# A change to a kernel

A Trainium2 kernel in raw Bass. Each change is traced through the code before it is run; then its result is given, and at the end why.

## The inputs

From the reference program:

~~~python
D_MODEL = 1024
BATCH = 1
SEQ = 512
DEPTH = 1
GRID_W = 64
N_Q_HEADS = 16
N_KV_HEADS = 4
HEAD_DIM = 64
ROPE_THETA = 10000.0
Q_BLOCK = 128
SSD_EXPAND = 2
D_INNER = SSD_EXPAND * D_MODEL
SSD_HEAD_DIM = 64
N_SSD_HEADS = D_INNER // SSD_HEAD_DIM
N_SSD_GROUPS = 4
D_STATE = 128
D_CONV = 5
CHUNK = 128
D_FF = 4 * D_MODEL
EPS = 1e-6
ATTN_Q_DIM = N_Q_HEADS * HEAD_DIM
ATTN_KV_DIM = N_KV_HEADS * HEAD_DIM
CONV_DIM = D_INNER + 2 * N_SSD_GROUPS * D_STATE
D_IN_PROJ = ATTN_Q_DIM + 2 * ATTN_KV_DIM + CONV_DIM + D_INNER + 2 * N_SSD_HEADS + 2 * D_MODEL
DEPTH_2 = 2
N_A = max(1, DEPTH_2 // 2)
N_B = DEPTH_2 - N_A
D_RNN = 1280
RNN_BLOCKS = 10
RNN_BW = D_RNN // RNN_BLOCKS
CONV_WIDTH = 4
LRU_C = 8.0
N_HEADS = 8
QK_NOPE = 128
QK_ROPE = 64
V_DIM = 128
KV_RANK = 256
Q_RANK = 384
ATTN_SCALE = (QK_NOPE + QK_ROPE) ** -0.5
_drawn_inputs = setup_inputs
def setup_inputs(seed=0):
    out = dict(first_inputs(seed))
    for name, value in second_inputs(seed + 1).items():
        if name != "x":
            out[name + "_2"] = value
    return out
def setup_inputs(seed=0):
    import zlib
    import numpy as np
    out = dict(_drawn_inputs(seed))
    spreads = {}
    factors = {'norm1_w': 8.0,
     'norm2_w': 5.822,
     'q_norm_w': 8.0,
     'k_norm_w': 8.0,
     'conv_b': 8.0,
     'ssd_D': 8.0,
     'ssd_norm_w': 8.0,
     'norm_a_2': 4.027,
     'b_rg_2': 8.0,
     'b_ig_2': 8.0,
     'norm_kv_2': 8.0,
     'kv_norm_2': 8.0,
     'norm_b_2': 8.0,
     'q_norm_2': 8.0,
     'final_norm_2': 2.839}
    for name, (base, spread) in spreads.items():
        noise = np.random.default_rng([zlib.crc32(name.encode()), seed]).standard_normal(out[name].shape)
        drawn = base * np.exp(spread * noise) if base else spread * noise
        out[name] = __import__('jax').numpy.asarray(drawn.astype(out[name].dtype))
    for name, factor in factors.items():
        out[name] = (out[name] * factor).astype(out[name].dtype)
    return out
~~~

## The kernel

This version passes the check below. Parts that the changes do not touch are left out, as marked.

~~~python
from contextlib import ExitStack
import concourse.bass as bass
from concourse import mybir
F32 = mybir.dt.float32
F32R = mybir.dt.float32r
BF16 = mybir.dt.bfloat16
ALU = mybir.AluOpType
ACT = mybir.ActivationFunctionType
AX = mybir.AxisListType.X
P = 128
D_MODEL, SEQ = 1024, 512
N_Q, N_KV, HD = 16, 4, 64
D_INNER, N_GROUPS, D_STATE, N_SSD = 2048, 4, 128, 32
D_FF = 4096
D_RNN, RNN_BLOCKS = 1280, 10
N_HEADS, QK_NOPE, QK_ROPE, V_DIM, KV_RANK, Q_RANK = 8, 128, 64, 128, 256, 384
# ... lines 17 to 19 left out
KT = D_MODEL // P
FOLDED = 2 * N_SSD
# ... lines 22 to 34 left out
CKT, CQT = KV_RANK // P, Q_RANK // P
VHEADS = 4
BPS = 4
SLAB = BPS * P
RAW_RING, RING = 4, 7
POOL_TURN = RAW_RING * RING
AHEAD = RING - 1
_PRM = [("norm1", KT), ("norm2", KT), ("qn", 1), ("kn", 1), ("cw", 5 * 24), ("cb", 24), ("ssdD", PAIRS),
        ("ssdn", PAIRS), ("na", KT), ("cw2", 4 * RT), ("cb2", RT), ("brg", RT), ("big", RT), ("lam", RT),
        ("nkv", KT), ("kvn", CKT), ("nb", KT), ("qn2", CQT), ("fin", KT), ("bada", 6 * KT), ("c", KT)]
# ... lines 45 to 51 left out
QK_AT = {name: j for j, name in enumerate(QK)}
# ... lines 53 to 56 left out
SCALE2 = (QK_NOPE + QK_ROPE) ** -0.5
# ... lines 58 to 92 left out
def plan():
    order, tiles, at = [], {}, 0
    def tile(name, blocks, advance=True):
        nonlocal at
        tiles[name] = (len(tiles), at, blocks)
        if advance:
            at += blocks
            order.append((name, blocks))
    def fill_slab():
        nonlocal at
        if at % BPS:
            order.append(("pad", BPS - at % BPS))
            at += BPS - at % BPS
    def values_of(g):
        fill_slab()
        for c in range(NCH):
            tile(("vh", g, c), VHEADS * CKT, advance=(c == NCH - 1))
    def pair_of(e, half):
        nonlocal at
        for i in range(len(PRODUCTS)):
            tiles[("sp", e, half, i)] = (len(tiles), at, BPS)
            at += BPS
        for block in QUARTERS:
            order.append((("aq", e, half, *block), BPS))
# ... lines 117 to 158 left out
    for t in range(CKT):
        tile(("ck", t), KT)
    tile(("kr",), KT)
    for t in range(CQT):
        tile(("cq", t), KT)
    values_of(0)
    tile(("kn", 0), CKT)
# ... lines 166 to 169 left out
    for h in range(1, N_HEADS):
        if h % 2 == 0:
            tile(("qr", h // 2), CQT)
        tile(("kn", h), CKT)
# ... lines 174 to 181 left out
    return tiles, order, at // BPS
TILES, ORDER, N_SLABS = plan()
# ... lines 184 to 211 left out
CONV_AT = {n: q for q, n in enumerate(CONV)}
# ... lines 213 to 215 left out
NORMS = ([("n1", KT), ("ssd", PAIRS)] + [(name, 1) for name in QK] + [("n2", KT), ("na", KT), ("nkv", KT), ("ckv", CKT), ("cq", CQT), ("fin", KT)])
NORM_AT, STAT_AT, _n = {}, {}, 0
for _j, (_name, _w) in enumerate(NORMS):
# ... lines 219 to 221 left out
ROOT_AT = {name: j for j, name in enumerate(TOKEN_NORMS)}
POOLED = {"ssd": PAIRS - 1, "n2": KT - 1, "na": KT - 1, "nkv": KT - 1, "ckv": CKT, "cq": CQT, "fin": KT - 2}
# ... lines 224 to 248 left out
def slab_of(name):
    return TILES[name][1] // BPS
RAW_OF, SUM_OF, RAW_FREE, _q = {}, {}, [], 0
for _i, _pair in enumerate([*PAIRS_OF_HIDDEN, None]):
    _q0 = slab_of(("sp", *_pair, 0)) if _pair else N_SLABS
    for _q in range(_q, _q0):
        RAW_OF[_q] = len(RAW_FREE)
        RAW_FREE.append(_q + 1)
    if _pair:
        for _j, _what in enumerate(PRODUCTS):
            if _what in WEIGHT_SUMS:
                SUM_OF[_q0 + _j] = (WEIGHT_SUMS.index(_what), len(WEIGHT_SUMS) * _i + WEIGHT_SUMS.index(_what) + 1)
            else:
                RAW_OF[_q0 + _j] = len(RAW_FREE) + _what
# ... lines 263 to 267 left out
for _name in TILES:
    _, _at, _b = TILES[_name]
    for _s in range(_at // BPS, (_at + _b - 1) // BPS + 1):
# ... lines 271 to 277 left out
    def settle(self, behind=0):
        self.eng.wait_ge(self.sem, self.n - behind)
def build(nc, d):
    with ExitStack() as ctx:
# ... lines 282 to 294 left out
        raw = [sb(f"w_raw{b}", [P, SLAB]) for b in range(RAW_RING)]
        whi = [sb(f"w_hi{b}", [P, SLAB], F32R) for b in range(RING)]
# ... lines 297 to 333 left out
        with Arena():
            ga_early = sb("gates_early", [P, N_EARLY, SEQ])
            fold = ga_early[:, N_EARLY - 1, 0:FOLDED]
# ... lines 337 to 386 left out
        with Arena():
            rope2 = (rs_ssd, rstd)
            turned_q = std
            ckH, ckL = sb("ckv_hi", [P, CKT, SEQ], F32R), sb("ckv_lo", [P, CKT, SEQ], F32R)
            cqH, cqL = sb("cq_hi", [P, CQT, SEQ], F32R), sb("cq_lo", [P, CQT, SEQ], F32R)
            krHL, krH = sb("krope_hi_over_lo", [P, SEQ], F32R), sb("krope_hi", [QK_ROPE + 1, SEQ], F32R)
            qrHH = [sb(f"qrope_hi_twice{b}", [P, SEQ], F32R) for b in range(2)]
            qrL = [sb(f"qrope_lo{b}", [QK_ROPE + 1, SEQ], F32R) for b in range(2)]
# ... lines 395 to 397 left out
            rstd_kv, gate_x3 = (sb(n, [P, SEQ]) for n in ("rstd_kv", "gate_third"))
# ... lines 399 to 405 left out
        M, S, OP = bank[3:5], bank[5:7], bank[7]
# ... lines 407 to 424 left out
        w_in = [sem(f"slab_in{b}") for b in range(RAW_RING)]
        hi_done, lo_done = sem("slab_hi"), sem("slab_lo")
        gemm_done = sem("tile_done")
# ... lines 428 to 440 left out
        rdyA, rdyB, rdyC, rdyY, rdyK, rdyX = (sem(f"ready_{n}") for n in "ABCYKX")
# ... lines 442 to 474 left out
        def wait_tile(eng, name):
            eng.wait_ge(gemm_done, TILES[name][0] + 1)
# ... lines 477 to 479 left out
        def gb(name):
            return bank[BANK_OF[name][0]]
        def inc_evac(ins, name):
            ins.then_inc(evac[BANK_OF[name][0]], 1)
# ... lines 484 to 502 left out
        def _(sp):
# ... lines 504 to 508 left out
            for p in range(KT):
                sp.dma_start(piece[p][:, :, :], d["ada"][p].rearrange("p (k n) -> p k n", k=2)).then_inc(ada_in[p], 16)
                if p == KT // 2:
                    sp.dma_start(raw[0][:, :], d["ws"][0]).then_inc(w_in[0], 16)
            for s in range(1, RAW_RING):
                sp.dma_start(raw[s][:, :], d["ws"][s]).then_inc(w_in[s], 16)
            sp.dma_start(tbc[:, :], d["tb"].partition_broadcast(P)).then_inc(s_rates, 16)
            whole = (RAW_OF[slab_of(("sp", *PAIRS_OF_HIDDEN[0], 0))] + RAW_RING) // RAW_RING * RAW_RING
            with sp.Fori(RAW_RING, whole, RAW_RING) as s0:
                for b in range(RAW_RING):
                    sp.wait_ge(lo_done, s0 + (b - RAW_RING + 1))
                    sp.dma_start(raw[b][:, :], d["ws"][bass.ds(s0 + b, 1)].rearrange("o p n -> (o p) n"))\
                        .then_inc(w_in[b], 16)
            for s in range(whole, N_RAW):
                sp.wait_ge(lo_done, RAW_FREE[s - RAW_RING])
                sp.dma_start(raw[s % RAW_RING][:, :], d["ws"][s]).then_inc(w_in[s % RAW_RING], 16)
# ... lines 525 to 532 left out
        def _(pool):
            def fill_attention():
                parts = [(r32(kH[g][HD:HD + 1, :]), 1.0) for g in range(N_KV)]
                for n, (part, value) in enumerate(parts):
# ... lines 537 to 549 left out
            squares = {}
            for i in range(1, PAIRS - 1):
                squares.setdefault(slab_of((between(i + 1) or [("so", N_GROUPS - 1, 0)])[0]) + (AHEAD + 1 if i + 1 in LATE_ROUND else 4), []).append(("ssd", i))
            for norm, kind in (("n2", "wo"), ("na", "m2"), ("nkv", "oa"), ("fin", "ob")):
                for m in range(1, POOLED[norm]):
                    tile = (kind, EIGHTHS - 1, m) if kind == "m2" else (kind, 1, m) if kind == "oa" else (kind, m)
                    squares.setdefault(min((TILES[tile][1] + TILES[tile][2] - 1) // BPS + RING, N_SLABS), []).append((norm, m))
            for norm, kind in (("ckv", "ck"), ("cq", "cq")):
                for i in range(1, POOLED[norm]):
                    squares.setdefault(slab_of((kind, i)) + RING, []).append((norm, i))
# ... lines 560 to 562 left out
                pool.wait_ge(swapped, j + 1)
                if j:
                    pool.wait_ge(rope_done, j)
                nc.gpsimd.tensor_tensor(t[3][:, :], t[j % 2][:, :], rope1[:, 0, :], ALU.mult).then_inc(rot_step, 1)
                nc.gpsimd.tensor_tensor(t[2][:, :], t[2][:, :], rope1[:, 1, :], ALU.mult).then_inc(rot_step, 1)
            def mask_exponents(i):
                for dd in range(2):
                    half, sign = Dm[:, 2 * dd:2 * dd + 2, :].rearrange("p r (c l) -> p (r c) l", c=NCH), 1 - 2 * dd
                    pool.wait_ge(raw_exp, 2 * i + dd + 1)
                    nc.gpsimd.affine_select(half, half, pattern=[[0, 2 * NCH], [sign, P]], compare_op=ALU.is_ge, fill=-1e30,
                                            base=0, channel_multiplier=-sign).then_inc(exp_masked, 1)
            def add_chunks(h):
                probs, out, at = probs_of(h), sq[h % 2], ADDED_AT + (NCH - 1) * h
                if h == 0:
                    pool.wait_ge(stat_mm, SUM_AT[QK[-1]])
                pool.wait_ge(exp_done, NCH * h + 2)
                if h >= 2:
                    pool.wait_ge(sums_taken, SCANNED + h - 1)
                nc.gpsimd.tensor_tensor(out[:, :], probs[:, 0, :], probs[:, 1, :], ALU.add).then_inc(chunks_added, 1)
                for c in range(2, NCH):
                    pool.wait_ge(exp_done, NCH * h + c + 1)
                    pool.wait_ge(chunks_added, at + c - 1)
                    nc.gpsimd.tensor_tensor(out[:, :], out[:, :], probs[:, c, :], ALU.add).then_inc(chunks_added, 1)
            last_ahead = slab_of(("gs", 0)) + AHEAD
            summed = {last_ahead - 3: range(0, 2), last_ahead - 1: range(2, 4), last_ahead + 1: range(4, N_Q)}
            masked_at = {}
            for i in range(PAIRS):
                masked_at.setdefault(slab_of(between(i)[0]) + AHEAD + 1, []).append(i)
            turns = {}
            for name in QK[:-1]:
# ... lines 593 to 599 stand in the diff
            def low(n, done):
                b = n % RING
                full = w_sum[SUM_OF[n][0]] if n in SUM_OF else raw[RAW_OF[n] % RAW_RING]
                pool.wait_ge(hi_done, done)
# ... lines 604 to 612 stand in the diff
                for i in masked_at.get(s, ()):
                    mask_exponents(i)
                for norm, k in squares.get(s, ()):
                    add_square(norm, k)
                for h in summed.get(s, ()):
                    add_chunks(h)
                    if h == 5:
                        rotate(QK[-1])
                if s == fill_at:
                    pool.wait_ge(lo_done, s)
                    pool.wait_ge(rdyB, PAIRS)
                    fill_attention()
                turns_of_ring = (end - s) // POOL_TURN
                if turns_of_ring > 1 and s not in mlp:
                    with pool.Fori(s, s + turns_of_ring * POOL_TURN, POOL_TURN) as s0:
                        for j in range(POOL_TURN):
                            low(s + j, s0 + (j + 1))
                    s += turns_of_ring * POOL_TURN
                for n in range(s, end):
                    if n in folded:
                        fold_low(n)
                    else:
                        low(n, n + 1)
            for norm, k in squares.get(N_SLABS, ()):
                add_square(norm, k)
        @block.scalar
        def _(act):
            a = Steps(act, a_step)
            A = nc.scalar.activation
            state = {"hi": 0}
            def hi_upto(s):
                while state["hi"] <= min(s, N_SLABS - 1):
# ... lines 645 to 648 left out
                    else:
                        full = raw[RAW_OF[n] % RAW_RING]
                        act.wait_ge(w_in[RAW_OF[n] % RAW_RING], 16 * (RAW_OF[n] // RAW_RING + 1))
# ... lines 652 to 654 left out
                    elif n >= RING:
                        act.wait_ge(gemm_done, LAST_TILE.get(n - RING, 0) + 1)
                    A(whi[n % RING][:, :], full[:, :], ACT.Copy).then_inc(hi_done, 1)
# ... lines 658 to 709 left out
            def gate_early(name):
                tile_in(name)
                inc_evac(A(ga_early[:, name[1], :], gb(name)[:, :], ACT.Tanh, scale=0.5), name)
# ... lines 713 to 718 left out
            inc_evac(A(dtF, gb(("dt",))[:, :], ACT.Copy), ("dt",))
# ... lines 720 to 808 left out
            def qk_copy(name):
# ... lines 810 to 814 left out
                inc_evac(A(t[j % 2][:, :], gb(name)[:, :], ACT.Copy, scale=col(name[0] + "n")), name)
# ... lines 816 to 827 left out
            for n, name in enumerate(QK):
# ... lines 829 to 841 left out
                if n == KVT:
                    for c in range(NCH):
# ... lines 844 to 846 left out
                        inc_evac(A(vv[:, c, :, :], gb(("v", c))[:, 0:N_KV * HD].rearrange("p (g d) -> p g d", g=N_KV),
# ... lines 848 to 924 left out
            for m in range(KT):
                if m >= 2:
                    act.wait_ge(mrg, m - 1)
                if m >= N_EARLY:
                    tile_in(("ga", m))
                    inc_evac(A(t[m % 2][:, :], gb(("ga", m))[:, :], ACT.Tanh, scale=0.5), ("ga", m))
                tile_in(("gs", m))
                inc_evac(A(t[2 + m % 2][:, :], gb(("gs", m))[:, :], ACT.Tanh, scale=0.5), ("gs", m))
# ... lines 933 to 958 left out
            def hidden_tile(m):
# ... lines 960 to 963 left out
                inc_evac(A(t[2 + m % 2][:, :], gb(name)[:, :], ACT.Relu), name)
# ... lines 965 to 971 left out
            def hidden_pair(i, e, half):
                for n, (made, done, src, out) in enumerate(((down_made, 0, lower, 1), (up_made, ONCE, upper, 0)), PLAIN + 2 * i):
# ... lines 974 to 989 left out
            for i, (e, half) in enumerate(PAIRS_OF_HIDDEN):
# ... lines 991 to 1019 left out
            def gates(n):
# ... lines 1021 to 1025 left out
                inc_evac(A(t[2][:, :], gb(("rg", n))[:, :], ACT.Tanh, scale=0.5, bias=hbr[:, n:n + 1]), ("rg", n))
# ... lines 1027 to 1029 left out
                inc_evac(A(t[4 + n % 2][:, :], gb(("ig", n))[:, :], ACT.Tanh, scale=0.5,
# ... lines 1031 to 1091 left out
            for k in range(KT):
                if k == 3:
                    root("nkv", 1.0 / D_MODEL)
                if k == 6:
                    keep_rows("nkv", rstd_kv)
                A(bH[:, k, :], xF[:, k, :], ACT.Copy, scale=col("nb", k)).then_inc(hiB, 1)
            def latent(norm, kind, tiles, n0):
                for i in range(tiles):
# ... lines 1100 to 1102 left out
                    if norm == "cq" and i < CKT:
                        act.wait_ge(ck_x, i + 1)
                    inc_evac(A(ckf[:, i, :], gb((kind, i))[:, :], ACT.Copy), (kind, i))
            latent("ckv", "ck", CKT, 0)
            hi_upto(slab_of(("cq", 0)) + AHEAD)
            root("ckv", 1.0 / KV_RANK)
            hi_upto(slab_of(("cq", 1)) + AHEAD)
            for i in range(CKT):
                act.wait_ge(ck_x, i + 1)
                A(ckH[:, i, :], t[i % 2][:, :], ACT.Copy).then_inc(hiK, 1)
            latent("cq", "cq", CQT, CKT)
            hi_upto(slab_of(("vh", 0, 0)) + AHEAD)
            root("cq", 1.0 / Q_RANK)
# ... lines 1116 to 1121 left out
            def values_in(g):
                for c in range(NCH):
                    name = ("vh", g, c)
                    tile_in(name)
                    inc_evac(A(vm[:, c, :, :], gb(name)[:, :], ACT.Copy), name)
# ... lines 1127 to 1135 left out
            def exponentials(h):
                b = h % 2
                for n, c in enumerate(BY_SIZE, NCH * h):
# ... lines 1139 to 1149 left out
            for i in range(CQT):
                act.wait_ge(ck_x, CKT + i + 1)
# ... lines 1152 to 1158 left out
            for rows in (slice(0, QK_ROPE), slice(QK_ROPE, P)):
                A(qrHH[0][rows, :], t[0][0:QK_ROPE, :], ACT.Copy).then_inc(tap_done, 1)
# ... lines 1161 to 1184 left out
            hi_upto(N_SLABS - 1)
# ... lines 1186 to 1198 left out
        def _(pe):
            mm = nc.tensor.matmul
            def start(name):
                b, used = BANK_OF[name]
                if used:
                    pe.wait_ge(evac[b], used)
                elif b == 2:
                    pe.wait_ge(ck_x, CKT + CQT)
            def weights(name):
                _, at, blocks = TILES[name]
                for n in range(at, at + blocks):
                    if n == at or n % BPS == 0:
                        pe.wait_ge(lo_done, n // BPS + 1)
                    yield n // BPS % RING, (n % BPS) * P
# ... lines 1213 to 1216 left out
            def rounded_of(made):
                for low, high in ((rdyA, hiA), (rdyB, hiB), (rdyC, hiC), (rdyK, hiK), (rdyX, hiX), (rdyY, hiY)):
                    if made is low:
                        return high
            def feature_tile(name, hi, lo, ready=None, mid=None, late=None):
                start(name)
                blocks = TILES[name][2]
                for k, (b, o) in enumerate(weights(name)):
                    if ready:
                        made, n = ready(k) if callable(ready) else (ready[0], ready[1] + k + 1)
                        pe.wait_ge(rounded_of(made), n)
                        mm(gb(name)[:, :], whi[b][:, o:o + P], hi(k), start=(k == 0), stop=False)
                        mm(gb(name)[:, :], wlo[b][:, o:o + P], hi(k), start=False, stop=False)
                        pe.wait_ge(made, n)
                        ins = mm(gb(name)[:, :], whi[b][:, o:o + P], lo(k), start=False, stop=(k == blocks - 1))
                    else:
                        ins = split_mm(gb(name)[:, :], whi[b][:, o:o + P], wlo[b][:, o:o + P], hi(k), lo(k), k == 0,
                                       k == blocks - 1)
                    if mid and k == blocks // 2 - 1:
                        mid()
                    if late and k == blocks - 3:
                        late()
                ins.then_inc(gemm_done, 1)
            def tile_pair(names, hi, lo, ready, first=0, end=KT):
# ... lines 1241 to 1244 left out
                for k, parts in enumerate(zip(*(weights(name) for name in names))):
# ... lines 1246 to 1251 left out
                    for name, (b, o) in zip(names, parts):
                        mm(gb(name)[:, :], whi[b][:, o:o + P], hi(k), start=(k == 0), stop=False)
                        mm(gb(name)[:, :], wlo[b][:, o:o + P], hi(k), start=False, stop=False)
                    pe.wait_ge(made, n)
                    for name, (b, o) in zip(names, parts):
                        ins = mm(gb(name)[:, :], whi[b][:, o:o + P], lo(k), start=False, stop=(k == blocks - 1))
                        if k == blocks - 1:
                            ins.then_inc(gemm_done, 1)
            def in_a(k):
                return aH[:, k, :]
            def in_a_lo(k):
                return aL[:, k, :]
# ... lines 1264 to 1365 left out
            dt_blocks = enumerate(weights(("dt",)))
            def dt_products(count):
                for _ in range(count):
                    k, (b, o) = next(dt_blocks)
                    pe.wait_ge(rdyA, k + 1)
                    mm(gb(("dt",))[:, :], whi[b][:, o:o + P], in_a(k), start=(k == 0), stop=False)
                    ins = mm(gb(("dt",))[:, :], whi[b][:, o:o + P], in_a_lo(k), start=False, stop=(k == KT - 1))
# ... lines 1373 to 1387 left out
            dt_products(KT - 2).then_inc(gemm_done, 1)
# ... lines 1389 to 1393 left out
            feature_tile(("B", 0), in_a, in_a_lo)
            feature_tile(("C", 0), in_a, in_a_lo)
# ... lines 1396 to 1406 left out
            feature_tile(("xs", 0), in_a, in_a_lo)
            feature_tile(("z", 0), in_a, in_a_lo)
            pe.wait_ge(decb, 1)
            pe.wait_ge(tot_e, 1)
            def mixer_tile(name, mid=None):
                if name[0] != "so":
                    feature_tile(name, in_a, in_a_lo)
                    return
                half = name[1] % 2 * PPG
                feature_tile(name, lambda k: bH[:, half + k, :], lambda k: bL(half + k), (rdyB, PPG * name[1]), mid)
            for i in range(PAIRS):
# ... lines 1418 to 1457 left out
                halves = [slice(hh * HD, (hh + 1) * HD) for hh in range(2)]
                for c in range(NCH):
                    w = slice(c * P, (c + 1) * P)
                    for hh, hp in enumerate(halves):
                        mm(YP[hp, w], XS[2][:, c, hp], Dm[:, hh, w], start=True, stop=False)
                    if c:
                        for hh, hp in enumerate(halves):
                            ins = mm(YP[hp, w], prev[:, 0, c - 1, hp], Ex[:, hh, w], start=False, stop=(c == NCH - 1))
                    if c < NCH - 1:
                        for hh, hp in enumerate(halves):
# ... lines 1468 to 1473 left out
            def value_tiles():
                blk = list(weights(("v", 0)))
                for c in range(NCH):
                    start(("v", c))
                    for k in range(KT):
                        b, o = blk[KVT * k]
                        ins = split_mm(gb(("v", c))[:, 0:W2], aH[:, k, c * P:(c + 1) * P], aL[:, k, c * P:(c + 1) * P],
                                       whi[b][:, o:o + W2], wlo[b][:, o:o + W2], k == 0, k == KT - 1)
                    ins.then_inc(gemm_done, 1)
# ... lines 1483 to 1542 left out
            for n, name in enumerate(QK):
                feature_tile(name, in_a, in_a_lo, mid=lambda: middle_of(n))
# ... lines 1545 to 1553 left out
                if name == ("q", QT - 3):
                    feature_tile(("ga", EARLY_IN_QK[name]), in_a, in_a_lo, mid=lambda: qk_stat(name))
# ... lines 1556 to 1561 left out
            for h in range(N_Q):
                u = h // 2
                if h == 0:
# ... lines 1565 to 1567 left out
                    feature_tile(("ga", EARLY_IN_QK[QK[-1]]), in_a, in_a_lo, mid=lambda: (scores_for_max(1, 1), chunks_of(0, 2, NCH)),
# ... lines 1569 to 1586 left out
            for m in range(KT):
                if m >= N_EARLY:
                    feature_tile(("ga", m), in_a, in_a_lo)
                feature_tile(("gs", m), in_a, in_a_lo, mid=None if m else last_sums)
                if m == 0:
                    turn_inverse(QT - 1)
                feature_tile(("wa", m), in_b, in_b_lo, (rdyB, PAIRS))
# ... lines 1594 to 1596 left out
            for m in range(KT):
                feature_tile(("wo", m), lambda k: cH[:, k, :], lambda k: cL[:, k, :], (rdyC, 0),
# ... lines 1599 to 1609 left out
            def product(name, out, moving, first=False):
                for j, (b, o) in enumerate(weights(name)):
                    both = moving(j)
                    mm(out[:, :].rearrange("p (two n) -> p two n", two=2), whi[b][:, o:o + P], both, start=(first and j == 0), stop=False,
                       skip_group_check=True)
                    ins = mm(out[:, LEFT], wlo[b][:, o:o + P], both[:, 0, :], start=False, stop=(j == BPS - 1), skip_group_check=True)
                ins.then_inc(gemm_done, 1)
# ... lines 1617 to 1641 left out
            tile_pair((("m1", 0), ("m1", 1)), in_a, in_a_lo, lambda k: (rdyA, KT + k + 1))
            for m in range(2, PLAIN):
                feature_tile(("m1", m), in_a, in_a_lo)
            def output_tile(e, m):
                first = hidden_at(e, 0, 0)
                feature_tile(("m2", e, m), lambda k: in_b(first + k), lambda k: in_b_lo(first + k), lambda k: (rdyB, 24 + HIDDEN * (e + 1)))
            for e, m in outputs_of(0, 0):
                output_tile(e, m)
            for i, (pair, outputs) in enumerate(zip(PAIRS_OF_HIDDEN, RUNS)):
                seven_products(i, *pair)
                for e, m in outputs:
                    output_tile(e, m)
            for kind, n in RNN_STEPS:
                if kind == "gates":
                    for w in ("rg", "ig"):
                        feature_tile((w, n), lambda k: xH[n % XB][:, :], lambda k: xL[n % XB][:, :], (rdyX, n))
                elif (kind, n) == ("xb", 0):
                    pe.wait_ge(nfull, 2 * KT)
                    feature_tile((kind, n), in_a, in_a_lo, (rdyA, 2 * KT), mid=lambda: stat("na", KT - 1))
                    rows("na")
                else:
                    feature_tile((kind, n), in_a, in_a_lo)
            def in_y(k):
                return bH[:, k, :] if k < KT else yH[k - KT][:, :]
            def in_y_lo(k):
                return bL(k) if k < KT else yL[k - KT][:, :]
            pe.wait_ge(mod_ready, 2)
            pe.wait_ge(rows_kept, 2)
            for part in range(2):
                k0 = part * RNN_HALF
                for m in range(KT):
                    feature_tile(("oa", part, m), lambda k: in_y(k0 + k), lambda k: in_y_lo(k0 + k),
                                 lambda k: (rdyB, 24 + EIGHTHS * HIDDEN + k0 + k + 1) if k0 + k < KT else (rdyY, k0 + k - KT + 1))
            wait_evac(pe, ("oa", 0, 1))
# ... lines 1676 to 1682 stand in the diff
                    for j in range(CKT):
                        stat("ckv", j)
                elif i >= CQT - 1:
                    pe.wait_ge(ck_x, CKT)
                    for j in range(i - 1 if i == CQT else 0, i):
                        stat("cq", j)
            for i in range(CQT):
                feature_tile(("cq", i), in_b, in_b_lo, (rdyB, 24 + EIGHTHS * HIDDEN + KT), mid=lambda: latent_squares(i))
                if i == 0:
                    rows("ckv")
            def values_tiles(g):
                w4 = VHEADS * V_DIM
                blk = list(weights(("vh", g, 0)))
                for c in range(NCH):
                    start(("vh", g, c))
                    w = slice(c * P, (c + 1) * P)
                    for k in range(CKT):
                        pe.wait_ge(rdyK, k + 1)
                        b, o = blk[VHEADS * k]
                        ins = split_mm(gb(("vh", g, c))[:, :], ckH[:, k, w], ckL[:, k, w],
                                       whi[b][:, o:o + w4], wlo[b][:, o:o + w4], k == 0, k == CKT - 1)
                    ins.then_inc(gemm_done, 1)
                    if (g, c) == (0, 1):
                        latent_squares(CQT)
            def key_tile(h):
                feature_tile(("kn", h), lambda k: ckH[:, k, :], lambda k: ckL[:, k, :])
            def query_rope_tile(u):
                feature_tile(("qr", u), lambda k: cqH[:, k, :], lambda k: cqL[:, k, :], (rdyK, CKT))
            def query_tile(h):
                feature_tile(("qn", h), lambda k: cqH[:, k, :], lambda k: cqL[:, k, :], (rdyK, CKT))
            def scores2(h):
# ... lines 1714 to 1718 left out
                for n, c in enumerate(BY_SIZE):
# ... lines 1720 to 1748 left out
            rows("cq")
            feature_tile(("gh", 0), in_b, in_b_lo)
            query_rope_tile(0)
            query_tile(0)
            feature_tile(("gh", 1), in_b, in_b_lo)
            def output_blocks(m, first, end):
# ... lines 1755 to 1758 left out
                for k in range(first, end):
                    b, o = (at + k) // BPS % RING, (at + k) % BPS * P
                    pe.wait_ge(lo_done, (at + k) // BPS + 1)
                    pe.wait_ge(rdyA, 4 * KT + k + 1)
                    ins = split_mm(gb(name)[:, :], whi[b][:, o:o + P], wlo[b][:, o:o + P], in_a(k), in_a_lo(k), k == 0, k == KT - 1)
                    if k == KT - 1:
                        ins.then_inc(gemm_done, 1)
                    elif m == 0 and (at + k + 1) % BPS == 0:
                        ins.then_inc(slab_used, 1)
            for h in range(N_HEADS):
# ... lines 1769 to 1777 left out
                if h + 2 < N_HEADS:
                    feature_tile(("gh", h + 2), in_b, in_b_lo, mid=lambda: turn_probs(h))
# ... lines 1780 to 1798 left out
            for m in range(3, KT - 2):
                feature_tile(("ob", m), in_a, in_a_lo)
            wait_evac(pe, ("ob", 0))
            def half_tile(name, half, mid):
                w, blocks = token_half(half), TILES[name][2]
                for k, (b, o) in enumerate(weights(name)):
                    ins = split_mm(gb(name)[:, w], whi[b][:, o:o + P], wlo[b][:, o:o + P], in_a(k)[:, w], in_a_lo(k)[:, w],
# ... lines 1806 to 1808 left out
                ins.then_inc(gemm_done, 1)
# ... lines 1810 to 1838 left out
        def _(ve):
# ... lines 1840 to 1848 left out
            V.tensor_tensor(fold, ident[:, 0:FOLDED], ident[:, FOLDED:P], ALU.add).then_inc(vec_prep, 1)
# ... lines 1850 to 1946 left out
            def conv_taps(name):
# ... lines 1948 to 1956 left out
                for n, j in enumerate((0, 1, 3, 4)):
# ... lines 1958 to 1965 left out
                    else:
                        inc_evac(ins, name)
# ... lines 1968 to 1974 left out
            def z_gate(i):
                name = ("z", i)
                ve.wait_ge(z_th, i + 1)
                inc_evac(V.scalar_tensor_tensor(zth[i % 2], zth[i % 2], 1.0, gb(name)[:, :], ALU.add, ALU.mult), name)
# ... lines 1979 to 1984 left out
            halves = [slice(half * NCH // 2, (half + 1) * NCH // 2) for half in range(2)]
            for x in (x_arg, dtT[:, :, :]):
                for c in halves:
                    v(V.tensor_tensor(x[:, c, :], psum[:, c, :], bias[:, c, :], ALU.add))
            for c in halves:
                v.settle(0 if c.start else 1)
                V.scalar_tensor_tensor(dtw[:, c, :], x_arg[:, c, :], -1.0, dtT[:, c, :], ALU.mult, ALU.min).then_inc(sp_x, 1)
            def log1p_by_halves(e, z, z_kept, z2, p, inv):
                def both(op, ready=lambda half: v.settle(1)):
                    for half, c in enumerate(halves):
# ... lines 1995 to 2006 left out
            for c in halves:
# ... lines 2008 to 2010 left out
            for c in halves:
# ... lines 2012 to 2034 left out
            def so_evac(name):
                _, g, m = name
                wait_tile(ve, name)
                if g == 0:
                    inc_evac(V.tensor_copy(xF[:, m, :], gb(name)[:, :]), name)
                else:
                    inc_evac(V.tensor_tensor(xF[:, m, :], xF[:, m, :], gb(name)[:, :], ALU.add), name)
# ... lines 2042 to 2046 left out
            for i in range(PAIRS):
# ... lines 2048 to 2052 left out
                for n, (buf, tab, dd) in enumerate(((XS[0], wS, 0), (XS[1], wS, 1))):
                    h0 = dd * N_SSD + 2 * i
                    ins = V.tensor_tensor(buf[:, :, :].rearrange("p c (h d) -> p c h d", h=2), xt,
# ... lines 2056 to 2234 left out
            for m in range(KT):
# ... lines 2236 to 2246 left out
                inc_evac(V.scalar_tensor_tensor(out[:, :], gate, 1.0, gb(("wa", m))[:, :], ALU.add, ALU.mult),
# ... lines 2248 to 2260 left out
            for m in range(KT):
                name = ("wo", m)
                wait_tile(ve, name)
                inc_evac(V.scalar_tensor_tensor(xF[:, m, :], gb(name)[:, :], modc[:, 2 * KT + m:2 * KT + m + 1],
# ... lines 2265 to 2293 left out
            def first_sums():
                blocks = h2[:, :, :].rearrange("p (j two) n -> p j two n", two=2)
# ... lines 2296 to 2307 left out
            def sums_low(n):
# ... lines 2309 to 2313 left out
                two = slice(2 * g, 2 * g + 2)
                V.tensor_tensor(T_split[:, j, two, 1, :], T_full[:, j, two, :], r32(T_split[:, j, two, 0, :]), ALU.subtract)\
                    .then_inc(t_ready, 1)
            def add_weights(i, part):
                n0 = RAW_OF[slab_of(("sp", *PAIRS_OF_HIDDEN[i], 0))]
                over, under, corner, beside = (raw[(n0 + j) % RAW_RING] for j in range(len(QUARTERS)))
# ... lines 2320 to 2322 left out
                for n in range(n0, n0 + 3) if part == 0 else (n0 + 3,):
                    ve.wait_ge(w_in[n % RAW_RING], 16 * (n // RAW_RING + 1))
# ... lines 2325 to 2349 left out
            def upper_left(i, name):
# ... lines 2351 to 2353 left out
                v(V.tensor_reduce(upper[:, LEFT], UP[:, :].rearrange("p (two n) -> p n two", two=2), AX, ALU.add))
# ... lines 2355 to 2366 left out
            def add_mlp(e, m):
                name = ("m2", e, m)
                wait_tile(ve, name)
                inc_evac(V.scalar_tensor_tensor(xF[:, m, :], gb(name)[:, :], modc[:, 5 * KT + m:5 * KT + m + 1],
# ... lines 2371 to 2397 left out
            for i, ((e, half), outputs) in enumerate(zip(PAIRS_OF_HIDDEN, RUNS)):
# ... lines 2399 to 2410 left out
                for n, (e2, m) in enumerate(outputs):
# ... lines 2412 to 2433 left out
            def conv_taps2(n):
                name, out = ("xb", n), xacc[n % XB]
                ve.wait_ge(c20, n + 1)
                for j in range(3):
# ... lines 2438 to 2443 left out
                    else:
                        inc_evac(ins, name)
# ... lines 2446 to 2463 left out
            def gate_y(n):
# ... lines 2465 to 2468 left out
                inc_evac(V.tensor_tensor(yF[:, :], gb(name)[:, :], xbi[:, n, :], ALU.mult), name)
# ... lines 2470 to 2512 left out
            def add_to_stream(name, m):
                wait_tile(ve, name)
                inc_evac(V.tensor_tensor(xF[:, m, :], xF[:, m, :], gb(name)[:, :], ALU.add), name)
# ... lines 2516 to 2524 left out
            wait_evac(ve, ("oa", 1, KT - 1))
            gain_low("nkv", KT - 1, aL, aH, hiA, 3 * KT, rdyA)
            for k in range(KT):
                if k == 3:
                    inverse("nkv")
                gain_low("nb", k, bL, bH, hiB, 24 + EIGHTHS * HIDDEN + KT, rdyB)
            for part in (krH, *qrL):
                v(V.memset(r32(part[QK_ROPE:QK_ROPE + 1, :]), 0.0))
            def compress(norm, gain, n0, tiles, lo):
                def low(i):
                    ve.wait_ge(hiK, n0 + i + 1)
                    hi = (ckH if lo is ckL else cqH)[:, i, :]
                    V.tensor_tensor(lo[:, i, :], t[i % 2][:, :], r32(hi), ALU.subtract).then_inc(rdyK, 1)
                inverse(norm)
                wait_rows(norm)
                for i in range(tiles):
                    if i >= 2:
                        low(i - 2)
                        ve.wait_ge(rdyK, n0 + i - 1)
                    V.scalar_tensor_tensor(t[i % 2][:, :], ckf[:, i, :], col(gain, i), PST[:, :], ALU.mult, ALU.mult)\
                        .then_inc(ck_x, 1)
                for i in range(max(0, tiles - 2), tiles):
                    low(i)
            R = QK_ROPE
            def turn_halves(rows):
                v.settle()
                v(V.stream_shuffle(turned_q[rows, :], t[1][rows, :], SWAP))
                v.settle()
                return V.tensor_tensor(t[0][rows, :], t[0][rows, :], turned_q[rows, :], ALU.add)
# ... lines 2554 to 2561 stand in the diff
                v.settle()
                v(V.tensor_tensor(t[1][0:R, :], t[2][0:R, :], rope2[1][0:R, :], ALU.mult))
                v(V.tensor_tensor(t[0][0:R, :], t[2][0:R, :], rope2[0][0:R, :], ALU.mult))
                v(turn_halves(slice(0, R)))
                v.settle()
                v(V.tensor_copy(krHL[0:R, :], t[0][0:R, :]))
                v(V.tensor_copy(krH[0:R, :], t[0][0:R, :]))
                v.settle()
                V.tensor_tensor(krHL[R:P, :], t[0][0:R, :], r32(krHL[0:R, :]), ALU.subtract).then_inc(kr_ready, 1)
                ve.wait_ge(kr_ready, 1)
            def rope_products(u):
                name = ("qr", u)
                wait_tile(ve, name)
                v(V.tensor_tensor(t[1][:, :], gb(name)[:, :], rope2[1][:, :], ALU.mult))
                inc_evac(V.tensor_tensor(t[0][:, :], gb(name)[:, :], rope2[0][:, :], ALU.mult), name)
            def rope_queries(u):
                wait_evac(ve, ("qr", u))
                ins = turn_halves(slice(0, P))
                if u:
                    v(ins)
                    v.settle()
                else:
                    ins.then_inc(tap_done, 1)
                    ve.wait_ge(tap_done, FIRST_ROPE + 1)
            for i in range(CKT):
                scale_tile(("ck", i), rstd_kv, lat_scaled)
            compress("ckv", "kvn", 0, CKT, ckL)
            for i in range(CQT):
                scale_tile(("cq", i), rstd_kv, lat_scaled)
                if i == 0:
                    rope_key_in()
            rope_key()
            compress("cq", "qn2", CKT, CQT, cqL)
            def key_low(h):
                b = h % 2
                ve.wait_ge(kn_hi, h + 1)
                inc_evac(V.tensor_tensor(knL[b][:, :], gb(("kn", h))[:, :], r32(knH[b][:, :]), ALU.subtract), ("kn", h))
            def query_low(h):
                b = h % 2
                ve.wait_ge(qn_hi, h + 1)
                inc_evac(V.tensor_tensor(qnL[b][:, :], gb(("qn", h))[:, :], r32(qnH[b][:, :]), ALU.subtract), ("qn", h))
            def query_rope(h):
                b, own, other = h % 2, slice(h % 2 * R, h % 2 * R + R), slice((h + 1) % 2 * R, (h + 1) % 2 * R + R)
# ... lines 2605 to 2611 left out
                V.tensor_tensor(qrL[b][0:R, :], t[0][own, :], r32(qrHH[b][own, :]), ALU.subtract).then_inc(qr_ready, 1)
            def first_query_rope_low():
                ve.wait_ge(tap_done, FIRST_ROPE + 3)
                V.tensor_tensor(qrL[0][0:R, :], t[0][0:R, :], r32(qrHH[0][0:R, :]), ALU.subtract).then_inc(qr_ready, 1)
# ... lines 2616 to 2636 left out
            def gate2(h):
                ve.wait_ge(gh_th, h + 1)
                inc_evac(V.scalar_tensor_tensor(G[h % 3][:, :], G[h % 3][:, :], 1.0, gb(("gh", h))[:, :], ALU.add,
# ... lines 2640 to 2646 left out
            scale_tile(("gh", 0), rstd_kv, gh_scaled)
# ... lines 2648 to 2652 left out
            scale_tile(("gh", 1), rstd_kv, gh_scaled)
            gate2(1)
            for h in range(N_HEADS):
# ... lines 2656 to 2671 left out
                if h + 2 < N_HEADS:
                    scale_tile(("gh", h + 2), rstd_kv, gh_scaled)
# ... lines 2674 to 2678 left out
            def add_half(m, half):
                name, w = ("ob", m), token_half(half)
                ve.wait_ge(gemm_done, TILES[name][0] + 1 + 2 * half)
                inc_evac(V.tensor_tensor(xF[:, m, w], xF[:, m, w], gb(name)[:, w], ALU.add), name)
# ... lines 2683 to 2702 left out
def kernel(x, c, w_ada, b_ada, norm1_w, norm2_w, w_in, q_norm_w, k_norm_w, conv_w, conv_b, A_log, dt_bias, ssd_D,
# ... lines 2704 to 2707 left out
    import numpy as np
    import concourse.bacc as bacc
    from concourse.bass_utils import run_bass_kernel_spmd
    f32 = np.float32
    def arr(a):
        return np.asarray(a, f32)
    w_in, w_in_b, w_in_a = arr(w_in)[0], arr(w_in_b_2)[0], arr(w_in_a_2)[0]
    w_so, w_wa, w_wo = arr(w_ssd_out)[0], arr(w_attn_out)[0], arr(w_o)[0]
    w_m1, w_m2, w_oa, w_ob = arr(w_mlp1)[0], arr(w_mlp2)[0], arr(w_out_a_2)[0], arr(w_out_b_2)[0]
    w_rg, w_ig, w_dkv = arr(w_rg_2)[0], arr(w_ig_2)[0], arr(w_dkv_2)
    w_uk, w_uv, w_uq = arr(w_uk_2), arr(w_uv_2), arr(w_uq_2)[0]
    HR = QK_ROPE // 2
    o_k = N_Q * HD
    o_v = o_k + N_KV * HD
    o_xs = o_v + N_KV * HD
    o_B = o_xs + D_INNER
    o_C = o_B + N_GROUPS * D_STATE
    o_z = o_C + N_GROUPS * D_STATE
    o_dt = o_z + D_INNER
    o_ga = o_dt + 2 * N_SSD
    o_gs = o_ga + D_MODEL
    def cols(w, a, i=0, n=P):
        return w[:, a + n * i:a + n * (i + 1)]
    turn_order = np.arange(QK_ROPE).reshape(2, 2, HR // 2).transpose(1, 0, 2).ravel()
    def matrix(name):
        kind, i = name[0], name[1] if len(name) > 1 else 0
        return {
            "dt": lambda: np.tile(cols(w_in, o_dt, 0, 2 * N_SSD), (1, P // FOLDED)), "B": lambda: cols(w_in, o_B, i),
            "C": lambda: cols(w_in, o_C, i), "xs": lambda: cols(w_in, o_xs, i), "z": lambda: cols(w_in, o_z, i),
            "so": lambda: cols(w_so[PPG * P * i:PPG * P * (i + 1)], 0, name[2]),
            "k": lambda: cols(w_in, o_k, i), "v": lambda: cols(w_in, o_v, 0, N_KV * HD), "q": lambda: cols(w_in, 0, i),
            "ga": lambda: cols(w_in, o_ga, i), "gs": lambda: cols(w_in, o_gs, i), "wa": lambda: cols(w_wa, 0, i),
            "wo": lambda: cols(w_wo, 0, i), "m1": lambda: cols(w_m1, 0, i),
            "aq": lambda: cols(w_m1.reshape(KT // 2, 2, P, D_FF)[:, name[3]].reshape(-1, D_FF), 0, HIDDEN * i + 2 * name[2] + name[4]),
# ... lines 2742 to 2748 stand in the diff
    stream = np.zeros((P, N_RAW * SLAB), f32)
    at = 0
    for name, blocks in ORDER:
        if name != "pad":
            w = matrix(name)
            stream[:, at:at + blocks * P] = w.reshape(-1, P, w.shape[1]).transpose(1, 0, 2).reshape(P, -1)
        at += blocks * P
    stream = np.ascontiguousarray(stream.reshape(P, N_RAW, SLAB).transpose(1, 0, 2))
    def feat(a):
        return arr(a).reshape(-1, P).T
    vectors = {
        "norm1": feat(norm1_w), "norm2": feat(norm2_w), "qn": feat(np.tile(arr(q_norm_w).ravel(), P // HD)),
        "kn": feat(np.tile(arr(k_norm_w).ravel(), P // HD)), "cw": feat(conv_w), "cb": feat(conv_b),
        "ssdD": feat(np.repeat(arr(ssd_D).ravel(), HD)), "ssdn": feat(ssd_norm_w), "na": feat(norm_a_2),
        "cw2": feat(conv_w_2), "cb2": feat(conv_b_2), "brg": feat(b_rg_2), "big": feat(b_ig_2),
        "lam": feat(lru_lambda_2), "nkv": feat(norm_kv_2), "kvn": feat(kv_norm_2), "nb": feat(norm_b_2),
        "qn2": feat(q_norm_2), "fin": feat(final_norm_2), "bada": feat(b_ada), "c": feat(c)}
    prm = np.ascontiguousarray(np.concatenate([vectors[n] for n, _ in _PRM], axis=1))
    r, s = np.arange(P)[:, None], np.arange(P)[None, :]
    blk = (r // HD == s // HD) / HD
    cst = np.concatenate([r == s, r <= s, r >= s, np.ones((P, P)), blk], axis=1).astype(f32)
    cstb = np.concatenate([r == s, np.where(s >= r, 0.0, -1e30), np.where(s <= r, 0.0, -1e30)], axis=1)
    cstb = cstb.astype(ml_dtypes.bfloat16)
    tok = np.arange(SEQ, dtype=f32)
    dim = np.arange(P) % HD
    half = HD // 2
    freq = 10000.0 ** (-2.0 * (dim % half % (half // 2)) / half)
    pos = np.where((dim < half)[:, None], tok[None] // 64, tok[None] % 64)
    ang = (pos.astype(f32) * freq[:, None].astype(f32)).astype(np.float64)
    sign = np.where(dim % half < half // 2, -1.0, 1.0)[:, None]
    rope1 = np.ascontiguousarray(np.stack([np.cos(ang), sign * np.sin(ang)], axis=1).astype(f32))
    dim = np.tile(turn_order, P // QK_ROPE)
    freq = 10000.0 ** (-2.0 * (dim % HR) / QK_ROPE)
    ang = (tok[None] * freq[:, None].astype(f32)).astype(f32).astype(np.float64)
    sign = np.where(dim < HR, 1.0, -1.0)[:, None]
    rope2 = np.ascontiguousarray(np.stack([np.cos(ang), sign * np.sin(ang)]).astype(f32))
# ... lines 2785 to 2788 left out
    inputs = {
        "prm": prm, "cst": cst, "cstb": cstb, "ws": stream, "rope1": rope1, "rope2": rope2,
        "tb": np.ascontiguousarray(np.concatenate([arr(dt_bias).ravel(), arr(A_log).ravel()])),
        "ada": np.ascontiguousarray(np.concatenate([scale_pieces, shift_pieces, later_mods.reshape(-1, P, ADA_W)])),
        "x": np.ascontiguousarray(arr(x)[0].T.reshape(KT, P, SEQ).transpose(1, 0, 2))}
# ... lines 2794 to 2800 left out
    out = np.asarray(res.results[0]["out"]).reshape(D_MODEL, SEQ)
    return np.ascontiguousarray(out.T)[None]
~~~

## The check

Each version is built for the chip and then run in the instruction-level simulator with its race detector on. The run must end, and the outputs must be finite and agree with the reference within bounds. A version can fail by a data race, a semaphore race, a deadlock, NaN or inf, wrong values, a read of memory that it has not written, or a refusal by the build. The simulator fills memory that was never written with NaN and refuses most reads of bytes that still belong to an earlier tile.

## Change 1, to the kernel above

~~~diff
--- before.py
+++ after.py
@@ -593,7 +593,7 @@
                 turns.setdefault(slab_of(name) + RING + (QK_AT[name] <= KVT), []).append(name)
             def fold_low(n):
                 b = n % RING
-                halves = [buf[:, :].rearrange("p (k two f) -> p k two f", two=2, f=FOLDED) for buf in (raw[n % RAW_RING], whi[b])]
+                halves = [buf[:, :].rearrange("p (k two f) -> p k two f", two=2, f=FOLDED) for buf in (raw[RAW_OF[n] % RAW_RING], whi[b])]
                 pool.wait_ge(hi_done, n + 1)
                 nc.gpsimd.tensor_tensor(halves[1][:, :, 1, :], halves[0][:, :, 1, :], r32(halves[1][:, :, 0, :]), ALU.subtract)\
                     .then_inc(lo_done, 1)
@@ -604,9 +604,9 @@
                 nc.gpsimd.tensor_tensor(wlo[b][:, :], full[:, :], r32(whi[b][:, :]), ALU.subtract)\
                     .then_inc(lo_done, 1)
             fill_at = slab_of(("so", N_GROUPS - 1, KT - 1))
-            folded = range(slab_of(("dt",)), slab_of(("dt",)) + KT // BPS)
+            folded = [slab_of(name) + j for name in (("dt",), ("kr",)) for j in range(KT // BPS)]
             mlp = range(slab_of(("sp", *PAIRS_OF_HIDDEN[0], 0)), slab_of(("m2", EIGHTHS - 1, 0)))
-            stops = sorted({0, folded.stop, mlp.start, mlp.stop, fill_at, *summed, *turns, *squares, *masked_at, N_SLABS} - {n for n in (*turns, *squares) if n > N_SLABS})
+            stops = sorted({0, slab_of(("dt",)) + KT // BPS, slab_of(("kr",)), slab_of(("kr",)) + KT // BPS, mlp.start, mlp.stop, fill_at, *summed, *turns, *squares, *masked_at, N_SLABS} - {n for n in (*turns, *squares) if n > N_SLABS})
             for s, end in zip(stops, stops[1:]):
                 for name in turns.get(s, ()):
                     rotate(name)
@@ -1676,7 +1676,11 @@
             feature_tile(("ck", 0), in_a, in_a_lo, (rdyA, 3 * KT), mid=lambda: stat("nkv", KT - 1))
             rows("nkv")
             feature_tile(("ck", 1), in_a, in_a_lo)
-            feature_tile(("kr",), in_a, in_a_lo)
+            start(("kr",))
+            for k, (b, o) in enumerate(weights(("kr",))):
+                mm(gb(("kr",))[:, :], whi[b][:, o:o + P], in_a(k), start=(k == 0), stop=False)
+                ins = mm(gb(("kr",))[:, :], whi[b][:, o:o + P], in_a_lo(k), start=False, stop=(k == KT - 1))
+            ins.then_inc(gemm_done, 1)
             def latent_squares(i):
                 if i == 0:
                     pe.wait_ge(rows_kept, 3)
@@ -2554,8 +2558,11 @@
             def rope_key_in():
                 name = ("kr",)
                 wait_tile(ve, name)
-                inc_evac(V.tensor_tensor(t[2][0:R, :], gb(name)[0:R, :], rstd_kv[0:R, :], ALU.mult), name)
+                v(V.tensor_tensor(t[2][0:R, :], gb(name)[0:R, :], rstd_kv[0:R, :], ALU.mult))
+                inc_evac(V.tensor_tensor(t[1][0:R, :], gb(name)[R:P, :], rstd_kv[R:P, :], ALU.mult), name)
                 wait_evac(ve, name)
+                v.settle()
+                v(V.tensor_tensor(t[2][0:R, :], t[2][0:R, :], t[1][0:R, :], ALU.add))
             def rope_key():
                 ve.wait_ge(rope2_in, 32)
                 ve.wait_ge(rdyK, CKT)
@@ -2742,7 +2749,7 @@
             "m2": lambda: cols(w_m2[HIDDEN * P * i:HIDDEN * P * (i + 1)], 0, name[2]),
             "xb": lambda: cols(w_in_a, 0, i), "gt": lambda: cols(w_in_a, D_RNN, i), "rg": lambda: w_rg[i],
             "ig": lambda: w_ig[i], "oa": lambda: cols(w_oa[D_RNN // 2 * i:D_RNN // 2 * (i + 1)], 0, name[2]), "ck": lambda: cols(w_dkv, 0, i),
-            "kr": lambda: np.pad(w_dkv[:, KV_RANK:][:, turn_order], ((0, 0), (0, P - QK_ROPE))), "cq": lambda: cols(w_in_b, 0, i),
+            "kr": lambda: np.tile(w_dkv[:, KV_RANK:][:, turn_order], (1, P // QK_ROPE)), "cq": lambda: cols(w_in_b, 0, i),
             "qr": lambda: np.concatenate([w_uq[:, h, QK_NOPE:][:, turn_order] for h in (2 * i, 2 * i + 1)], axis=1), "kn": lambda: w_uk[:, i],
             "qn": lambda: w_uq[:, i, :QK_NOPE], "vh": lambda: w_uv[:, VHEADS * i:VHEADS * (i + 1)].reshape(KV_RANK, VHEADS * V_DIM), "gh": lambda: cols(w_in_b, Q_RANK, i),
             "ob": lambda: cols(w_ob, 0, i)}[kind]()
~~~

### Trace

1. The hunks in order.
 - Hunk 1: `fold_low` takes `raw[RAW_OF[n] % RAW_RING]` in place of `raw[n % RAW_RING]`.
 - Hunk 2: `folded` becomes a list holding the two slabs of `("dt",)` and the two of `("kr",)`; `stops` gains the start and end of `kr`.
 - Hunk 3: the PE's `kr` tile uses two products per block, both from `whi`.
 - Hunk 4: `rope_key_in` reads PSUM rows 0:64 into `t[2][0:R]`, rows 64:128 into `t[1][0:R]`, then adds.
 - Hunk 5: the host fills the `kr` columns with two copies of the 64 weights in place of weights and zeros.

2. Hunk 1: does the raw slot match the writer? ACT reads `raw[RAW_OF[n] % RAW_RING]`, after `w_in[RAW_OF[n] % RAW_RING]`. For `dt`, before the first hidden pair, `RAW_OF[q] = len(RAW_FREE)` counts from 0, so it equals n and the slot is unchanged. For `kr`, past the pairs, sum slabs have taken no raw slot, so `RAW_OF` is the right index. Pool waits `hi_done >= n+1`, which follows the arrival ACT waited for. SP refills that slot only after `lo_done` reaches `RAW_FREE`, which is Pool's own increment. Closed.

3. Hunk 2: is `kr` aligned to a slab? `slab_of` floors, so a misaligned tile would put part of a neighbour into `folded`. Among the tiles seen before it are those of 8 blocks (`xb`, `gt`, `ck`), pairs of 1-block gates (10 each of `rg` and `ig`, 20 blocks), `oa` with 5 blocks times 16 tiles = 80, and `m2` with eight tiles per eighth. All these sums divide by 4. The order lines are partly left out, but the printed sizes keep alignment. `kr` has 8 blocks: two whole slabs.

4. Do the new stops disturb the rolled Pool loop? With `kr` start and end as stops, a segment from `kr` start holds at most two slabs, so `turns_of_ring` is 0 and the straight loop tests `n in folded`. Earlier and later segments contain no folded slab beyond those at the start of the stream. Lookups keyed on the added `s` values give either nothing new or what was already a stop. `lo_done` still rises once per slab, in order. Closed.

5. The fold's arithmetic: with `two=2, f=64`, each 128-column block is (copy 0, copy 1). Pool writes copy 1 of `whi` as raw copy 1 minus rounded copy 0. Hunk 5 makes the copies equal, so this is the low part of the same weights, in `turn_order`. Output row r is hi, row 64+r is lo.

6. Hunk 3: `start(("kr",))` keeps the bank wait, `weights` keeps both `lo_done` waits, and the trips are k=0 (`start=True`) to k=7 (`stop=True` on the second product). `gemm_done` rises once. The products are [128,128] by [128,512] into one bank. Both `in_a` and `in_a_lo` were waited for by `ck 0`. PE reads `whi` only after Pool's in-place write, through `lo_done`; ACT reuses `whi` only after `gemm_done`. The sum of the two row halves has hi·hi, hi·lo, lo·hi and lo·lo: sufficient. The unwritten `wlo` is not read. Closed.

7. Hunk 4, legality: the second product takes PSUM from partition 64 and SBUF `rstd_kv` from 64, and writes SBUF from 0. One PSUM input, one SBUF input. A changed output quadrant is also used in `krHL[R:P, :]` from `t[0][0:R, :]`. The add's inputs both start at partition 0. `rstd_kv` is a full [P, SEQ] tile. Legal.

8. Hunk 4, read after write: `wait_evac` covers the `t[1]` write, `v.settle()` covers the `t[2]` write, then the add is counted by `v`. `rope_key` starts its arithmetic after another `v.settle()`, so it sees the sum and its write of `t[1]` follows the add's read. The bank's release is on the second product, behind the first on the same engine; `rope_products` has the same release form. Closed.

9. Hunk 4, who used `t[1]` last? The order on DVE is: `compress("ckv", "kvn", 0, CKT, ckL)`, then `scale_tile(("cq", 0), ...)`, then `rope_key_in()`. With CKT = 2, compress writes `t[0]` and `t[1]` (ck_x 1, 2), ACT copies them (hiK 1, 2), and DVE ends with `low(0)`, `low(1)`. `low(1)` waits hiK >= 2, reads `t[1]`, writes `ckL[:, 1, :]` and takes rdyK to 2. ACT's read is thus over, but is DVE's own read in `low(1)` finished when `rope_key_in` writes `t[1][0:R]`?

10. Waits between the two: `wait_tile` on `kr` is `gemm_done`, fired by a PE tile before `cq`. The body of `scale_tile` is left out; a wait there for tile `("cq", 0)` gives no later point, since PE runs `rows("ckv")` after that tile and compress already did `wait_rows("ckv")`. `v.settle()` is only after the new write, and `low` counts on rdyK, not on `v`. No printed wait for rdyK >= 2 precedes the write. The first such wait on this path is `ve.wait_ge(rdyK, CKT)` in `rope_key`, after `rope_key_in` has already written `t[1]`.

11. Does queue order suffice? The Trainium skill's Vector engine page says that an op not held may start before the earlier one has finished, and that the DRAIN is no data-visibility fence; it measures read after write, and does not state a write-after-read guarantee. The kernel itself waits for such pairs: for three tiles compress runs `low(i - 2)`, then `ve.wait_ge(rdyK, n0 + i - 1)`, and only then rewrites `t[i % 2]`; `rope_key` ends with `ve.wait_ge(kr_ready, 1)` before compress rewrites `t[0]`. Those waits have no other printed consumer. Before the change, `rope_key_in` wrote only `t[2]`, and `t[1]` was first rewritten behind the rdyK wait. The new line moves a `t[1]` write in front of that guard.

12. Other users of `t[1]` at that point: ACT's `cq` high copies wait for ck_x above CKT, which come after `rope_key`. The `ckv` squares work from the tile in PSUM. No further conflict.

13. Weighing: folding, ring slots, stops, matmul and host layout hold together, and in-order execution would give right values. What remains is an unordered read and write of `t[1][0:R]`, by `low(1)` and the second product of `rope_key_in`. A race detector that demands completion for same-engine overlap would report it on every schedule. The remaining doubt is whether the unseen `scale_tile` closes it or the detector accepts same-queue order. The forecast is a data race on `t[1]`.

Verdict before the run: it fails with a data race (chance of passing: 23 in 100).

### Result

The version failed with a data race.

~~~text
RaceCondition: Single-core race (core 0)
WRITE(tmp1) without proper synchronization with prior op READ(tmp1) which is DVE instruction #1337, but this WRITE is only synchronized with DVE instructions through #1335.
Prior Instruction I-18948 : DVE TensorTensor wait:S[hi_K]>=2 out=[dt.float32r@ckv_lo_set+512:[[1024, 128], [1, 512]]] in=[dt.float32@tmp1_set:[[512, 128], [1, 512]], dt.float32@ckv_hi_set+512:[[1024, 128], [1, 512]]] op=AluOpType.subtract  update:S[ready_K]++1
Current Instruction I-18954 : DVE TensorTensor out=[dt.float32@tmp1_set:[[512, 64], [1, 512]]] in=[dt.float32@bank1_set+32768:[[512, 64], [1, 512]], dt.float32@rstd_kv_set+32768:[[512, 64], [1, 512]]] op=AluOpType.mult  update:S[tile_evacuated1]++1
~~~

## Trying a fix

Steps 9 to 11 found it: tmp1 is `t[1]`, the prior READ #1337 (I-18948) is `low(1)`, and the WRITE I-18954 is the second product, synchronized only through #1335. A `rdyK` wait for `CKT` must precede that product, as `rope_key` has it too late.

~~~diff
--- before.py
+++ after.py
@@ -2560,4 +2560,5 @@
                 wait_tile(ve, name)
                 v(V.tensor_tensor(t[2][0:R, :], gb(name)[0:R, :], rstd_kv[0:R, :], ALU.mult))
+                ve.wait_ge(rdyK, CKT)
                 inc_evac(V.tensor_tensor(t[1][0:R, :], gb(name)[R:P, :], rstd_kv[R:P, :], ALU.mult), name)
                 wait_evac(ve, name)
~~~

`rdyK` reaches `CKT` = 2 only through `low(0)` and `low(1)`, both issued earlier on the same engine, so the wait covers #1337 and cannot deadlock. `low(1)` itself waited for ACT's read. The counts stay as they were. The remaining risk is a fault hidden so far: the bank's release after two reads, the in-place add, or values from the folded slabs. The trace closed these, so a pass is likely. Chance of passing: 88 in 100.

The patched version passed the check.

The run confirms that the wait cures the race. It does not prove each hunk alone, and the patched version was not run on a chip. All of the change is kept. The first product, which writes only `t[2]`, stays ahead of the wait. The printed `ve.wait_ge(rdyK, CKT)` in `rope_key` now asks for nothing new.

## Why change 1 failed

The rule behind the message: on DVE, a write needs a wait or an explicit drain covering the engine's own earlier read.

The held model on the Trainium skill's Vector engine page suggests a chip would be unharmed: the second product's inputs start in quadrant 2 after quadrant 0, so it waits for every earlier Vector instruction. By that model the added wait only states an order that the chip already keeps. No chip run is shown.

The trace in hindsight. The forecast was right, and by the true cause; steps 9 to 11 decided it.

Step 11 cites ops that are "not held" but does not test the new product; its start quadrant 2 follows quadrant 0, so the page's model holds it. That bears on the chip, not on the message.

Step 10 reasoned about the left-out body of `scale_tile`, and step 12's word on the `ckv` squares rests on a left-out line of `latent`. The first result settles both doubts of step 13: `scale_tile` supplied no sufficient order, and the detector does not accept same-queue order for these two DVE instructions. The patched version passed, so the folding, slots and matmul of steps 2 to 6 survive the check together. Step 3's alignment rested partly on left-out order lines.

To carry over. When a change gives a scratch buffer an earlier write, find its last reader, the same engine's included, and check that the new write is preceded by a wait on an increment by that reader, or by an instruction ordered after that read, or, where reader and writer share an engine, by an explicit drain between them; a wait on an increment that is ordered only after an instruction before the reader does not cover it.
